# Column-window mask of the neighbourhood attention: compact table, its loading, its broadcast over rows and its waits

A Trainium2 kernel in raw Bass, reviewed for correctness before it was run.

## The reference

~~~python
import jax, jax.numpy as jnp
from jax import lax
import numpy as np
D_MODEL = 1024
BATCH = 1
SEQ = 128
DEPTH = 1
DEC_BATCH = 1
DEC_SEQ = 512
PAST_LEN = 256
GRID_W = 64
GLA_HEADS = 4
GLA_DK = 64
GLA_DV = 128
GLA_QK = GLA_HEADS * GLA_DK
GLA_V = GLA_HEADS * GLA_DV
GLA_LOWRANK = 16
GLA_GATE_NORM = 16.0
GLA_CHUNK = 64
NA_HEADS = 8
NA_HD = 64
NA_W = NA_HEADS * NA_HD
NA_WIN_ROWS = 8
NA_WIN_COLS = 16
D_FF = 2816
CONV_W = 3
EPS = 1e-6
Q_BLOCK = 128
IN_SIZES = (GLA_QK, GLA_QK, GLA_V, GLA_V, GLA_LOWRANK, GLA_LOWRANK, NA_W, NA_W, NA_W, D_MODEL, D_MODEL)
D_IN = sum(IN_SIZES)
kernel_name = 'hybrid_gla_natten_prefix_dit_step'
def rmsnorm(x, g):
    xf = x.astype(jnp.float32)
    y = xf * lax.rsqrt(jnp.mean(xf * xf, axis=-1, keepdims=True) + EPS)
    return (y * g.astype(jnp.float32)).astype(x.dtype)
def ada_mod(cond, w, b):
    m = (jax.nn.silu(cond) @ w + b)[:, None, :]
    return jnp.split(m, 6, axis=-1)
def split_in(u):
    idx = np.cumsum(IN_SIZES)[:-1].tolist()
    return jnp.split(u, idx, axis=-1)
def gla_scan(q, k, v, log_a, s0):
    B, T, H, DK = q.shape
    DV = v.shape[-1]
    C = GLA_CHUNK
    N = T // C
    f32 = jnp.float32
    qc = q.astype(f32).reshape(B, N, C, H, DK)
    kc = k.astype(f32).reshape(B, N, C, H, DK)
    vc = v.astype(f32).reshape(B, N, C, H, DV)
    bc = jnp.cumsum(log_a.astype(f32).reshape(B, N, C, H, DK), axis=2)
    b_last = bc[:, :, -1]
    causal = jnp.tril(jnp.ones((C, C), dtype=bool))[None, None, :, :, None, None]
    diff = bc[:, :, :, None] - bc[:, :, None, :]
    decay = jnp.exp(jnp.where(causal, diff, -jnp.inf))
    scores = jnp.einsum('bnthd,bnshd,bntshd->bnhts', qc, kc, decay)
    o_intra = jnp.einsum('bnhts,bnshv->bnthv', scores, vc)
    kv_chunk = jnp.einsum('bnshd,bnshv->bnhdv', kc * jnp.exp(b_last[:, :, None] - bc), vc)
    def step(s, inp):
        a_last, kv = inp
        return jnp.exp(a_last)[..., None] * s + kv, s
    s_final, s_start = lax.scan(step, s0.astype(f32),
                                (jnp.moveaxis(b_last, 1, 0), jnp.moveaxis(kv_chunk, 1, 0)))
    o_inter = jnp.einsum('bnthd,nbhdv->bnthv', qc * jnp.exp(bc), s_start)
    o = (o_intra + o_inter).reshape(B, T, H, DV)
    return o.astype(v.dtype), s_final.astype(s0.dtype)
def gla_bidir(q, k, v, la_f, la_b, s0_f, s0_b):
    o_f, s_f = gla_scan(q, k, v, la_f, s0_f)
    flip = lambda a: jnp.flip(a, axis=1)
    o_b, s_b = gla_scan(flip(q), flip(k), flip(v), flip(la_b), s0_b)
    return o_f + flip(o_b), s_f, s_b
def ctx_attention(q, k, v):
    B, L, H, HD = q.shape
    nb = L // Q_BLOCK
    qb = jnp.moveaxis(q.reshape(B, nb, Q_BLOCK, H, HD), 1, 0)
    def one(qblk):
        s = jnp.einsum('bqhd,bkhd->bhqk', qblk, k).astype(jnp.float32) * (HD ** -0.5)
        p = jax.nn.softmax(s, axis=-1)
        return jnp.einsum('bhqk,bkhd->bqhd', p.astype(v.dtype), v)
    o = lax.map(one, qb)
    return jnp.moveaxis(o, 0, 1).reshape(B, L, H, HD)
def na_latent_attention(q, k, v, k_ctx, v_ctx, rpb):
    B, T, H, HD = q.shape
    rows = T // GRID_W
    wr = min(NA_WIN_ROWS, rows)
    wc = NA_WIN_COLS
    scale = HD ** -0.5
    qg = q.reshape(B, rows, GRID_W, H, HD)
    kg = k.reshape(B, rows, GRID_W, H, HD)
    vg = v.reshape(B, rows, GRID_W, H, HD)
    r = jnp.arange(rows)
    row_start = jnp.clip(r - wr // 2, 0, rows - wr)
    key_rows = row_start[:, None] + jnp.arange(wr)[None, :]
    k_rows = kg[:, key_rows]
    v_rows = vg[:, key_rows]
    s_loc = jnp.einsum('brqhd,brikhd->bhrqik', qg, k_rows).astype(jnp.float32) * scale
    cidx = jnp.arange(GRID_W)
    col_start = jnp.clip(cidx - wc // 2, 0, GRID_W - wc)
    in_win = (cidx[None, :] >= col_start[:, None]) & (cidx[None, :] < col_start[:, None] + wc)
    dr_idx = key_rows - r[:, None] + NA_WIN_ROWS - 1
    dc_idx = jnp.clip(cidx[None, :] - cidx[:, None], -(wc - 1), wc - 1) + NA_WIN_COLS - 1
    bias = rpb.astype(jnp.float32)[:, dr_idx[:, None, :, None], dc_idx[None, :, None, :]]
    s_loc = jnp.where(in_win[None, None, None, :, None, :], s_loc + bias[None], -jnp.inf)
    n_loc = wr * GRID_W
    s_ctx = jnp.einsum('brqhd,blhd->bhrql', qg, k_ctx).astype(jnp.float32) * scale
    s = jnp.concatenate([s_loc.reshape(B, H, rows, GRID_W, n_loc), s_ctx], axis=-1)
    p = jax.nn.softmax(s, axis=-1).astype(v.dtype)
    p_loc = p[..., :n_loc].reshape(B, H, rows, GRID_W, wr, GRID_W)
    p_ctx = p[..., n_loc:]
    o = (jnp.einsum('bhrqik,brikhd->brqhd', p_loc, v_rows)
         + jnp.einsum('bhrql,blhd->brqhd', p_ctx, v_ctx))
    return o.reshape(B, T, H, HD)
def conv_ffn(h, w_up, w_conv, b_conv, w_down):
    u = h @ w_up
    ch = u.shape[-1]
    u = lax.conv_general_dilated(u, w_conv[:, None, :], window_strides=(1,),
                                 padding=((CONV_W // 2, CONV_W // 2),),
                                 dimension_numbers=('NWC', 'WIO', 'NWC'),
                                 feature_group_count=ch) + b_conv
    a, g = jnp.split(u, 2, axis=-1)
    return (a * jax.nn.silu(g)) @ w_down
def block(x, cond, lp, ctx=None):
    (w_ada, b_ada, g_mix, w_in, w_af, b_af, w_ab, b_ab, g_gla, g_qn, g_kn, rpb,
     w_gla_o, w_na_o, w_out, g_ffn, w_up, w_conv, b_conv, w_down) = lp
    B, T, _ = x.shape
    sh1, sc1, gt1, sh2, sc2, gt2 = ada_mod(cond, w_ada, b_ada)
    h = rmsnorm(x, g_mix) * (1 + sc1) + sh1
    gq, gk, gv, gr, zf, zb, nq, nk, nv, m_gla, m_na = split_in(h @ w_in)
    q = gq.reshape(B, T, GLA_HEADS, GLA_DK) * (GLA_DK ** -0.5)
    k = gk.reshape(B, T, GLA_HEADS, GLA_DK)
    v = gv.reshape(B, T, GLA_HEADS, GLA_DV)
    la_f = (jax.nn.log_sigmoid((zf @ w_af + b_af).astype(jnp.float32)) / GLA_GATE_NORM).reshape(B, T, GLA_HEADS, GLA_DK)
    la_b = (jax.nn.log_sigmoid((zb @ w_ab + b_ab).astype(jnp.float32)) / GLA_GATE_NORM).reshape(B, T, GLA_HEADS, GLA_DK)
    if ctx is None:
        s0_f = jnp.zeros((B, GLA_HEADS, GLA_DK, GLA_DV), x.dtype)
        s0_b = s0_f
    else:
        k_ctx, v_ctx, s0_f, s0_b = ctx
    o_gla, s_f, s_b = gla_bidir(q, k, v, la_f, la_b, s0_f, s0_b)
    b_gla = (rmsnorm(o_gla, g_gla).reshape(B, T, GLA_V) * jax.nn.silu(gr)) @ w_gla_o
    qn = rmsnorm(nq.reshape(B, T, NA_HEADS, NA_HD), g_qn)
    kn = rmsnorm(nk.reshape(B, T, NA_HEADS, NA_HD), g_kn)
    vn = nv.reshape(B, T, NA_HEADS, NA_HD)
    if ctx is None:
        o_na = ctx_attention(qn, kn, vn)
    else:
        o_na = na_latent_attention(qn, kn, vn, k_ctx, v_ctx, rpb)
    b_na = o_na.reshape(B, T, NA_W) @ w_na_o
    mix = (jax.nn.sigmoid(m_gla) * b_gla + jax.nn.sigmoid(m_na) * b_na) @ w_out
    x = x + gt1 * mix
    h2 = rmsnorm(x, g_ffn) * (1 + sc2) + sh2
    x = x + gt2 * conv_ffn(h2, w_up, w_conv, b_conv, w_down)
    return x, (kn, vn, s_f, s_b)
def setup_inputs(seed: int = 0) -> dict:
    key = jax.random.key(seed)
    ks = jax.random.split(key, 28)
    nrm = lambda kk, shape, s=1.0: jax.random.normal(kk, shape, jnp.float32) * s
    gain = lambda kk, shape: 1.0 + 0.02 * jax.random.normal(kk, shape, jnp.float32)
    L = DEPTH
    return {
        'x_prompt': nrm(ks[0], (BATCH, SEQ, D_MODEL)),
        'x_sample': nrm(ks[1], (DEC_BATCH, DEC_SEQ, D_MODEL)),
        'c': nrm(ks[2], (DEC_BATCH, D_MODEL)),
        'cache_na_k': nrm(ks[3], (DEC_BATCH, L, PAST_LEN, NA_HEADS, NA_HD)),
        'cache_na_v': nrm(ks[4], (DEC_BATCH, L, PAST_LEN, NA_HEADS, NA_HD)),
        'state_gla_fwd': nrm(ks[5], (DEC_BATCH, L, GLA_HEADS, GLA_DK, GLA_DV), 2.0),
        'state_gla_bwd': nrm(ks[6], (DEC_BATCH, L, GLA_HEADS, GLA_DK, GLA_DV), 2.0),
        'c_ctx': nrm(ks[7], (D_MODEL,)),
        'w_ada': nrm(ks[8], (L, D_MODEL, 6 * D_MODEL), 0.3 * D_MODEL ** -0.5),
        'b_ada': nrm(ks[9], (L, 6 * D_MODEL), 0.02),
        'g_norm_mix': gain(ks[10], (L, D_MODEL)),
        'w_in': nrm(ks[11], (L, D_MODEL, D_IN), D_MODEL ** -0.5),
        'w_alpha_fwd': nrm(ks[12], (L, GLA_LOWRANK, GLA_QK), GLA_LOWRANK ** -0.5),
        'b_alpha_fwd': nrm(ks[13], (L, GLA_QK), 0.1),
        'w_alpha_bwd': nrm(ks[14], (L, GLA_LOWRANK, GLA_QK), GLA_LOWRANK ** -0.5),
        'b_alpha_bwd': nrm(ks[15], (L, GLA_QK), 0.1),
        'g_gla_norm': gain(ks[16], (L, GLA_DV)),
        'g_q_norm': gain(ks[17], (L, NA_HD)),
        'g_k_norm': gain(ks[18], (L, NA_HD)),
        'rpb': nrm(ks[19], (L, NA_HEADS, 2 * NA_WIN_ROWS - 1, 2 * NA_WIN_COLS - 1), 0.1),
        'w_gla_o': nrm(ks[20], (L, GLA_V, D_MODEL), GLA_V ** -0.5),
        'w_na_o': nrm(ks[21], (L, NA_W, D_MODEL), NA_W ** -0.5),
        'w_out': nrm(ks[22], (L, D_MODEL, D_MODEL), D_MODEL ** -0.5),
        'g_norm_ffn': gain(ks[23], (L, D_MODEL)),
        'w_up': nrm(ks[24], (L, D_MODEL, 2 * D_FF), D_MODEL ** -0.5),
        'w_conv': nrm(ks[25], (L, CONV_W, 2 * D_FF), CONV_W ** -0.5),
        'b_conv': nrm(ks[26], (L, 2 * D_FF), 0.02),
        'w_down': nrm(ks[27], (L, D_FF, D_MODEL), D_FF ** -0.5),
    }
def reference(x_prompt, x_sample, c, cache_na_k, cache_na_v, state_gla_fwd, state_gla_bwd,
              c_ctx, w_ada, b_ada, g_norm_mix, w_in, w_alpha_fwd, b_alpha_fwd, w_alpha_bwd,
              b_alpha_bwd, g_gla_norm, g_q_norm, g_k_norm, rpb, w_gla_o, w_na_o, w_out,
              g_norm_ffn, w_up, w_conv, b_conv, w_down):
    xp = x_prompt
    xs = x_sample
    cond_ctx = c_ctx[None, :]
    new_k, new_v, new_sf, new_sb = [], [], [], []
    for l in range(DEPTH):
        lp = (w_ada[l], b_ada[l], g_norm_mix[l], w_in[l], w_alpha_fwd[l], b_alpha_fwd[l],
              w_alpha_bwd[l], b_alpha_bwd[l], g_gla_norm[l], g_q_norm[l], g_k_norm[l], rpb[l],
              w_gla_o[l], w_na_o[l], w_out[l], g_norm_ffn[l], w_up[l], w_conv[l], b_conv[l], w_down[l])
        xp, (kc, vc, sf, sb) = block(xp, cond_ctx, lp)
        new_k.append(kc)
        new_v.append(vc)
        new_sf.append(sf)
        new_sb.append(sb)
        xs, _ = block(xs, c, lp, (cache_na_k[:, l], cache_na_v[:, l], state_gla_fwd[:, l], state_gla_bwd[:, l]))
    new_cache_na_k = jnp.stack(new_k, axis=1)
    new_cache_na_v = jnp.stack(new_v, axis=1)
    new_state_gla_fwd = jnp.stack(new_sf, axis=1)
    new_state_gla_bwd = jnp.stack(new_sb, axis=1)
    return (xp, xs, new_cache_na_k, new_cache_na_v, new_state_gla_fwd, new_state_gla_bwd)
_drawn_inputs = setup_inputs
def setup_inputs(seed=0):
    import zlib
    import numpy as np
    out = dict(_drawn_inputs(seed))
    spreads = {}
    factors = {'cache_na_k': 8.0,
     'cache_na_v': 7.984,
     'state_gla_fwd': 8.0,
     'state_gla_bwd': 8.0,
     'g_gla_norm': 37.787,
     'g_q_norm': 8.0,
     'g_k_norm': 8.049,
     'rpb': 8.0,
     'w_na_o': 2.776,
     'g_norm_ffn': 8.0,
     'b_conv': 8.0}
    for name, (base, spread) in spreads.items():
        noise = np.random.default_rng([zlib.crc32(name.encode()), seed]).standard_normal(out[name].shape)
        drawn = base * np.exp(spread * noise) if base else spread * noise
        out[name] = __import__('jax').numpy.asarray(drawn.astype(out[name].dtype))
    for name, factor in factors.items():
        out[name] = (out[name] * factor).astype(out[name].dtype)
    return out
~~~

## The kernel before

This version passed the check below.

Parts that the change does not touch are left out, as marked.

~~~python
from contextlib import ExitStack
import concourse.bass as bass
from concourse import mybir
P = 128
F32 = mybir.dt.float32
F32R = mybir.dt.float32r
U8 = mybir.dt.uint8
I32 = mybir.dt.int32
ACT = mybir.ActivationFunctionType
ALU = mybir.AluOpType
AX = mybir.AxisListType
D = 1024
NK = D // P
SAMPLE, CONTEXT = 512, 128
TOK = SAMPLE + CONTEXT
NT = TOK // P
HALF = TOK // 2
BANK = 512
PAST = 256
GH, DK, DV = 4, 64, 128
NH, HD = 8, 64
GRID_W, ROWS = 64, 8
GC = 16
WR, WC = 8, 16
D_FF = 2816
NF = D_FF // P
EPS = 1e-6
MASKED = -8e30
IN_Z = 1536
IN_NA, IN_MGLA, IN_MNA = 1568, 3104, 4128
C_Z = 0
C_GLA = 1
C_NA = C_GLA + 12
C_MG = C_NA + 12
C_POST = C_MG + 8
C_OUT = C_POST + 16
C_UP = C_OUT + 8
N_PLAIN = 2
C_WIN = C_UP + 2 * N_PLAIN
H_DOWN = C_WIN + 7 * (NF - N_PLAIN)
L_DOWN = C_WIN + 6 * (NF - N_PLAIN)
N_DOWN = NF
def in_order(cycle, cycles, first=1):
    seen = {}
    for c in cycles:
# ... lines 46 to 49 left out
CYCLES = range(N_PLAIN - 1, NF + 1)
PRODUCTS = in_order([("P1", 0), ("P5", 0), ("P6", 0), ("P7", 0), ("P4", 0), ("P3", 0), ("P2", 0)], CYCLES)
HIGHS = in_order([("A12", 0), ("A11", -1), ("S1", -1), ("S2", -1), ("S3", -1), ("A22", -1), ("S4", -1)], CYCLES)
LOWS = in_order([("A12", 0), ("A11", -1), ("S1", -1), ("S3", -1), ("A22", -1), ("S4", -1)], CYCLES)
SUMS = in_order([("S2", -1), ("S4", -1)], CYCLES)
POOLED = in_order([("S1", -1), ("S3", -1)], CYCLES, 2 + 1)
ADDED = in_order([("C11", 1), ("U2", 0), ("U3", 0), ("U4", 0), ("C22", 0), ("C21", 0), ("C12", 0)], CYCLES)
LAST_READ = {"P5": "C22", "P6": "U2", "P3": "C12", "P7": "U3", "P2": "C11", "P4": "C21"}
OF = {"P1": "A11", "P2": "A12", "P3": "S4", "P4": "A22", "P5": "S1", "P6": "S2", "P7": "S3"}
ADA_FIRST = 16
ADA_GROUPS = 4
# ... lines 61 to 63 left out
OUT_BANK = {(0, 0): ("PJ", 0), (1, 0): ("PJ", 1), (2, 0): ("PA", 2), (0, 1): ("PA", 3), (1, 1): ("PJ", 2), (2, 1): ("PJ", 3),
            (3, 0): ("PA", 0), (3, 1): ("PA", 1), (4, 0): ("PJ", 1), (4, 1): ("PJ", 3)}
DOWN_BANK = {(0, 0): ("PA", 0), (1, 0): ("PA", 1), (2, 0): ("PA", 2), (3, 0): ("PA", 3), (4, 0): ("PJ", 0),
             (0, 1): ("PJ", 1), (1, 1): ("PJ", 2), (2, 1): ("PJ", 3), (3, 1): ("PA", 0), (4, 1): ("PA", 1)}
OUT_ORDER = [(0, 0), (1, 0), (2, 0), (0, 1), (1, 1), (2, 1), (3, 0), (4, 0), (3, 1), (4, 1)]
DOWN_ORDER = [(t, c) for c in range(2) for t in range(5)]
KEYS = [(0, 256), (64, 0), (192, 0), (256, 512)]
NEAR = 2 * P
NV_TILES = [0, 128, 256, 384, 512, 64, 192, 320]
GATE_K = [(0, 0, 3), (0, 3, 5), (0, 5, 8), (1, 0, 4), (1, 4, 8)]
N_LEVEL = 8
def hybrid_dit_step(nc, x_prompt, x_sample, c, cache_k, cache_v, state_f, state_b, c_ctx, w_ada, b_ada,
# ... lines 76 to 78 left out
    with ExitStack() as ctx:
# ... lines 80 to 82 left out
        def sem(name):
            return ctx.enter_context(nc.semaphore(name))
# ... lines 85 to 94 left out
        RAW = 3712
# ... lines 96 to 98 left out
        H = RAW + 24576
        h_hi = at("h_hi", H, [NK, TOK], F32R)
        h_lo = at("h_lo", H + 20480, [NK, TOK], F32R)
        R = H + 40960
        x_rows = at("x_rows", R + 25600, [NT, D])
        ada = [at(f"ada{g}", o, [NK, 4 * P]) for g, o in enumerate((H, R + 0, R + 46080, R + 62464))]
        mod_rows = at("mod_rows", R + 91232, [4, P])
        x_sq2 = at("x_sq2", R + 93280, [D])
        xT = at("xT", R + 107616, [NK, TOK])
        x_sq = at("x_sq", R + 87136, [D])
        h_t = at("h_t", R + 25600, [2, TOK])
        x_ss = at("x_ss", R + 99424, [NT])
        x_rs = at("x_rs", R + 99456, [NT])
        offset = at("offset", R + 99488, [NK])
        cond32 = at("cond32", R + 101376, [NK, 32])
        cond_sig = at("cond_sig", R + 102400, [2 * NK])
        cond = at("cond", R + 102464, [2, NK])
        rpb_rows = at("rpb_rows", R + 5120, [NH, ROWS, 31])
        rpb_wide = at("rpb_wide", R + 128096, [NH, ROWS, 48])
        vec_rows = at("vec_rows", R + 104000, [3, P])
        kc_tok = at("kc_tok", R + 13312, [2, NH * HD])
        third_hi = at("third_hi", R + 78848, [8, P], F32R)
        third_lo = at("third_lo", R + 82944, [8, P], F32R)
        window = at("window", R + 0, [3 * NEAR])
        level_mask = at("level_mask", R + 3584, [N_LEVEL, P], U8)
        bias8 = at("bias8", R + 5120, [NH, 384])
        kcT = at("kcT", R + 17408, [4, PAST])
        vc = at("vc", R + 21504, [2, NH * HD])
        nqk = at("nqk", R + 25600, [8, TOK])
        nv_tok = at("nv_tok", R + 46080, [NT, NH * HD])
        nv_between = [at(f"nv_between{n}", R + o, [NH * HD]) for n, o in enumerate((64512, 3072, 132192))]
        v_tok = at("v_tok", R + 56320, [NT, GH * DV])
        lvl = at("lvl", R + 66560, [2, 4, TOK])
        lvl2 = at("lvl2", R + 46080, [4, TOK])
        la_e = at("la_e", R + 66560, [4, TOK])
        la_m = at("la_m", R + 76800, [4, TOK])
        Y = at("Y", R + 87040, [4, NT, P + 1])
        U = at("U", R + 97376, [12, TOK])
        A = at("A", R + 107616, [2, NT, 2, P])
        kt = at("kt", R + 97376, [2, NT, 256])
        S = at("S", R + 87040, [2, 4, 2, DV])
        nvraw = at("nvraw", R + 128096, [4, TOK])
# ... lines 141 to 181 left out
        U_LEN = 648
# ... lines 183 to 227 left out
        PJ = ctx.enter_context(nc.psum_tensor("PJ", [P, 4 * BANK], F32))
        PA = ctx.enter_context(nc.psum_tensor("PA", [P, 4 * BANK], F32))
# ... lines 230 to 317 left out
        def _(sp):
            def chunk(slot, n, src, col, free, k=8, src2=None):
                if free is not None:
                    sp.wait_ge(lo_done, free)
                    sp.sem_inc(slot_freed, 1)
                if src2 is None:
                    sp.dma_start(wraw[:, slot, 0:4, :], src[:, n:n + 4, bass.ds(col, P)]).then_inc(raw_in[slot], 16)
                    sp.dma_start(wraw[:, slot, 4:k, :], src[:, n + 4:n + k, bass.ds(col, P)]).then_inc(raw_in[slot], 16)
                else:
                    sp.dma_start(wraw[:, slot, 0:4, :], src[:, 0:4, bass.ds(col, P)]).then_inc(raw_in[slot], 16)
                    sp.dma_start(wraw[:, slot, 4:8, :], src2[:, 0:4, bass.ds(col, P)]).then_inc(raw_in[slot], 16)
            def ada_piece(at_, q):
                return w_ada_v[:, 2 * q:2 * q + 2, at_:at_ + 4 * P] if isinstance(at_, int) else \
                    w_ada_v[:, 2 * q:2 * q + 2, bass.ds(at_, 4 * P)]
            sp.dma_start(ident[:, :], tables[:, 0:128]).then_inc(tab_in, 16)
            for n in range(2):
                sp.dma_start(x_rows[:, 2 * n:2 * n + 2, :], xs_v[:, 2 * n:2 * n + 2, :]).then_inc(x_in[n], 16)
            sp.dma_start(x_rows[:, NT - 1, :], x_prompt[0]).then_inc(x_in[2], 16)
            def ada_group(g):
                for part in range(2):
                    at_ = part * D + g * 256
                    sp.dma_start(ada[g][:, :, part * 256:part * 256 + 256], w_ada_v[:, :, at_:at_ + 256]).then_inc(ada_in[g], 16)
            chunk(0, 0, w_in_v, IN_Z, None)
            ada_group(0)
            chunk(1, 0, w_in_v, 0, None)
            ada_group(1)
            chunk(0, 0, w_in_v, P, 1)
            ada_group(2)
            ada_group(3)
            sp.dma_start(ones[:, :], tables[:, 128:256]).then_inc(ones_in, 16)
            sp.dma_start(blk64[:, :], tables[:, 256:384]).then_inc(ones_in, 16)
            chunk(1, 0, w_in_v, 2 * P, 2)
            with sp.Fori(0, 4) as i:
                chunk(0, 0, w_in_v, i * 256 + 384, i * 2 + 3)
                chunk(1, 0, w_in_v, i * 256 + 512, i * 2 + 4)
            chunk(0, 0, w_in_v, 11 * P, 11)
            with sp.Fori(0, 10) as i:
                chunk(1, 0, w_in_v, i * 256 + IN_NA, i * 2 + C_NA - 1)
                chunk(0, 0, w_in_v, i * 256 + (IN_NA + 128), i * 2 + C_NA)
            chunk(1, 0, w_in_v, IN_MNA, C_POST - 1)
            chunk(0, 0, w_go_v, 0, C_POST, src2=w_no_v)
            chunk(1, 0, w_in_v, IN_MNA + P, C_POST + 1)
            sp.wait_ge(nvt_cp, len(NV_TILES))
            sp.wait_ge(pv_cp, 20)
            sp.wait_ge(ko_ps, 1)
            sp.wait_ge(nv_stored, 16)
            def ada_rest_piece(a, at_):
                sp.dma_start(ada_rest[:, a, :, :], ada_piece(at_, a)).then_inc(ada_in[a], 16)
            for a in range(4):
                ada_rest_piece(a, ADA_FIRST * P)
            sp.wait_ge(rows_zero, 1)
# ... lines 369 to 382 left out
            merge_loads(NK - 2, last=True)
            def wide_chunk(g, n, src, after, slot):
                c, q = n // (src.shape[1] // 2), n % (src.shape[1] // 2)
                if after:
# ... lines 387 to 404 left out
            for j in range(N_PLAIN, NF):
# ... lines 406 to 415 left out
                for at_, names in ((j * P, ("A11", "A12")), (j * P + D_FF, ("A21", "A22"))):
                    for half, name in enumerate(names):
                        sp.dma_start(raw_part(j, name), w_up_v[:, 4 * half:4 * half + 4, at_:at_ + P]).then_inc(pair_in[j % 2], 16)
            for n in range(1, N_DOWN):
                if n < 3:
# ... lines 421 to 423 left out
        def _(pool):
# ... lines 425 to 441 left out
            for q in range(ROWS):
                src = rpb[0, :, ROWS - 1 - q:2 * ROWS - 1 - q, :].unsqueeze(0).to_broadcast([GC, NH, ROWS, 31])
                pool.dma_start(rpb_rows[q:q + ROWS * (GC - 1) + 1:ROWS, :, :, :], src).then_inc(rpb_in, 16)
            lo(1, 4)
            lo(0, 5)
            for q in range(GC):
                if q == 0:
                    pool.wait_ge(rpb_in, 16 * ROWS)
                pool.dma_start(rpb_wide[q * ROWS:(q + 1) * ROWS, :, :, q + 1:q + 32], rpb_rows[q * ROWS:(q + 1) * ROWS, :, :, :])\
                    .then_inc(rpb_in, 16)
# ... lines 452 to 454 left out
            lo(1, 10)
            pool.wait_ge(rpb_in, 16 * (ROWS + GC))
            pool.wait_ge(kct_ps, 1)
            for o in range(3):
                ins = pool.tensor_scalar(bias8[:, :, o * P:(o + 1) * P].rearrange("p h (c r) -> p h r c", r=ROWS),
                                         rpb_wide[:, :, :, o * GC:(o + 1) * GC], 8.0, None, ALU.mult)
                if o < 2:
                    lo(o, o + 11)
            ins.then_inc(bias8_set, 1)
            lo(0, 13)
            with pool.Fori(0, 6) as i:
                lo(1, i * 2 + C_NA + 1)
                lo(0, i * 2 + C_NA + 2)
            lo(1, C_MG + 1)
            lo(0, C_MG + 2)
            pool.wait_ge(tile_freed, C_NA + 8)
            pool.wait_ge(o_ps, 6)
            for n in range(4):
                pool.tensor_tensor(qk_rs[n][:, 1, :], nqk[:, 4 + n, :], nqk[:, 4 + n, :], ALU.mult).then_inc(sqk_set, 1)
            pool.wait_ge(bias8_set, 1)
            pool.wait_ge(mask_in, 32)
            pool.wait_ge(nvt_ps, len(NV_TILES))
            def table(j, lo_at, n, src):
                for r in range(2):
                    ins = pool.tensor_tensor(bias[:, r, lo_at:lo_at + n], bias8[:, 2 * j + r, src:src + n],
                                             window[:, lo_at:lo_at + n], ALU.add)
                ins.then_inc(bias_set, 1)
            def lo_in_parts(slot, ready):
                pool.wait_ge(hi_done, ready)
                for k in range(0, NK, 2):
                    ins = pool.tensor_tensor(wlo[:, slot, k:k + 2, :], wraw[:, slot, k:k + 2, :],
                                             whi[:, slot, k:k + 2, :].bitcast(F32), ALU.subtract)
                ins.then_inc(lo_done, 1)
            for j in range(4):
                if j:
                    pool.wait_ge(sc_mx, 10 * j - 8)
                table(j, NEAR, NEAR, P)
                if j:
                    lo_in_parts(1, j * 2 + C_MG + 1)
                    pool.wait_ge(sc_mx, 10 * j - 4)
                else:
                    pool.wait_ge(nqk_set, 2)
                table(j, 0, NEAR, P // 2)
                if j:
                    pool.wait_ge(sc_mx, 10 * j - 2)
                table(j, 2 * NEAR, NEAR, 0)
                if j:
                    lo_in_parts(0, j * 2 + C_MG + 2)
            with pool.Fori(0, NK) as j:
                lo(1, j * 2 + C_POST + 1)
                lo(0, j * 2 + C_POST + 2)
            lo(1, C_OUT + 1)
            lo(0, C_OUT + 2)
            for n in range(2, 8):
                g = C_OUT + n
                pool.wait_ge(hi_done, g + 1)
                pool.tensor_tensor(out_w[:, n - 2, 1, :].unsqueeze(1), wraw[:, g % 2, :, :].rearrange("p k n -> p (k n)").unsqueeze(1),
                                   out_w[:, n - 2, 0, :].bitcast(F32).unsqueeze(1), ALU.subtract).then_inc(lo_done, 1)
            lo(1, C_UP + 1)
            lo(0, C_UP + 2)
            def first_tokens(k0):
                span = slice(0, 3 * P)
                for k in range(k0, k0 + 4):
                    ins = pool.tensor_tensor(h2f[:, k, span], h_hi[:, k, span].bitcast(F32), h_lo[:, k, span].bitcast(F32), ALU.add)
                ins.then_inc(pooled_set, 1)
            def pair1_low(slot):
                pool.wait_ge(hi_done, C_UP + 4 - slot)
# ... lines 522 to 553 left out
            for n in range(N_DOWN):
                if n == 0:
                    pool.wait_ge(hi_done, H_DOWN + 1)
                    for k in range(2):
                        ins = pool.tensor_tensor(wide(first_lo)[:, k, :], first_raw[k][:, :], wide(first_hi)[:, k, :].bitcast(F32),
                                                 ALU.subtract)
                    ins.then_inc(lo_done, 1)
                else:
                    lo(n % 2 ^ 1, H_DOWN + n + 1)
# ... lines 563 to 1083 left out
        def _(act):
# ... lines 1085 to 1089 left out
            def shifted(k, t_set, t, shift, hi_set):
                act.wait_ge(t_set, k + 1)
                act.activation(h_hi[:, k, 0:SAMPLE], t[:, k % 2, 0:SAMPLE], ACT.Identity, bias=shift[:, 0:1])
                act.activation(h_hi[:, k, SAMPLE:TOK], t[:, k % 2, SAMPLE:TOK], ACT.Identity, bias=shift[:, 1:2]).then_inc(hi_set, 1)
            conv = w_conv[0].rearrange("t (r n) -> t r n", n=P)
            act.dma_start(vec_rows[V_C:V_C + 8, 1, :], c[0].rearrange("(r n) -> r n", n=P)).then_inc(cvec_in, 16)
            act.dma_start(vec_rows[V_CCTX:V_CCTX + 8, 1, :], c_ctx.rearrange("(r n) -> r n", n=P)).then_inc(cvec_in, 16)
            act.dma_start(vec_rows[0:88, 1, :], conv[1:3].rearrange("t r n -> (t r) n")).then_inc(cvec_in, 16)
            for v, at_, n in ((w_conv[0, 0], V_W0, 44), (b_ada[0], V_BADA, 48), (g_mix[0], V_GMIX, 8), (g_ffn[0], V_GFFN, 8),
                              (b_af[0], V_BAF, 2), (b_ab[0], V_BAB, 2), (g_gla[0], V_GGLA, 1)):
                act.dma_start(vec_rows[at_:at_ + n, 0, :], v.rearrange("(r n) -> r n", n=P)).then_inc(vec_in, 16)
            act.dma_start(vec_rows[0:44, 2, :], b_conv[0].rearrange("(r n) -> r n", n=P)).then_inc(vec_in, 16)
            for v, at_, o in ((g_q[0], V_GQ, 0), (g_k[0], V_GK, 0), (g_q[0], V_GQ, 64), (g_k[0], V_GK, 64)):
                act.dma_start(vec_rows[at_:at_ + 1, 0, o:o + HD], v.rearrange("(r n) -> r n", n=HD)).then_inc(vec_in, 16)
            act.wait_ge(cvec_done, 1)
            act.activation(cond_sig[:, :], vec[:, 1, V_C:V_C + 16], ACT.Sigmoid).then_inc(cond_sg, 1)
# ... lines 1106 to 1113 left out
            act.wait_ge(x_sq2d, 3)
            act.activation(x_rs[:, :], x_ss[:, :], ACT.Ln, bias=eps[:, :], scale=1.0 / D).then_inc(rs_ln, 1)
            act.wait_ge(rs_ln, 1)
            act.activation(x_rs[:, :], x_rs[:, :], ACT.Exp, scale=-0.5).then_inc(rs_done, 1)
            act.wait_ge(raw_in[0], 32)
            act.activation(fourfold(whi), first_rows(wraw), ACT.Copy).then_inc(hi_done, 1)
            for t in (0, 1, 3):
                if t == 3:
                    hi(1, 1)
                act.wait_ge(xt_ps, t + 1)
                act.activation(xT[:, :, t * P:(t + 1) * P], x_bank(t).rearrange("p (f n) -> p f n", n=P), ACT.Copy)\
                   .then_inc(xt_cp_act, 1)
            for k in range(NK):
                act.wait_ge(ht_set, k + 1)
                act.activation(h_hi[:, k, :], h_t[:, k % 2, :], ACT.Copy).then_inc(hhi_set, 1)
                if k == 1:
                    act.wait_ge(raw_in[0], 64)
                    act.activation(third_hi[:, :, :], wraw[:, 0, :, :], ACT.Copy).then_inc(hi_done, 1)
                if k == 3:
                    act.dma_start(window[:, :], tables[:, 384:384 + 3 * NEAR]).then_inc(mask_in, 16)
                    act.dma_start(level_mask[:, :, :].bitcast(I32), level_masks).then_inc(mask_in, 16)
            def gla_tile(n, slot, loaded):
                hi(slot, loaded)
                act.activation(by_half(U[:, n - 1, :]), halves(PA if n == 2 else PJ, slot), ACT.Copy).then_inc(tile_freed, 1)
            def log_gates(d):
                for m in (2 * d, 2 * d + 1):
                    act.wait_ge(la_ps, m + 1)
                    act.activation(by_half(la_e[:, m, :]), halves(PA, m % 2), ACT.Abs,
                                   bias=vec[:, 0, V_BAF + m:V_BAF + m + 1]).then_inc(la_abs, 1)
                for m in (2 * d, 2 * d + 1):
                    act.wait_ge(la_abs, m + 1)
                    act.activation(la_e[:, m, :], la_e[:, m, :], ACT.Exp, scale=-1.0).then_inc(la_exp, 1)
                    act.wait_ge(la_exp, m + 1)
                    act.activation(la_e[:, m, :], la_e[:, m, :], ACT.Ln, bias=one[:, :]).then_inc(la_ln, 1)
            act.wait_ge(tile_ready, 1)
            gla_tile(1, 1, 2)
            act.wait_ge(tile_ready, 2)
            act.activation(by_half(z[0:64, :]), halves(PJ, 0)[0:64], ACT.Copy).then_inc(tile_freed, 1)
# ... lines 1152 to 1213 left out
            def gla_rms(hd):
                act.wait_ge(og_st, hd + 1)
                act.activation(by_half(og_rs[:, :]), halves(PA, 0), ACT.Ln, bias=eps[:, :], scale=1.0 / DV).then_inc(og_ln, 1)
                act.wait_ge(og_ln, hd + 1)
                act.activation(og_rs[:, :], og_rs[:, :], ACT.Exp, scale=-0.5).then_inc(og_rsd, 1)
# ... lines 1219 to 1221 left out
            def qk_ln(n):
                act.wait_ge(sq_ps, n + 1)
                act.activation(qk_rs[n][:, :, :].rearrange("p x (b n) -> p (x b) n", b=2),
                               (PA if n == 1 else PJ)[:, :].rearrange("p (b n) -> p b n", b=4)[:, :, 0:HALF], ACT.Ln,
                               bias=eps[:, :], scale=1.0 / HD).then_inc(sq_ln, 1)
            def qk_exp(n):
                act.wait_ge(sq_ln, n + 1)
# ... lines 1229 to 1240 left out
            def values_out(s):
# ... lines 1242 to 1248 left out
                if i < 4:
                    act.activation(ona[:, 0:SAMPLE].rearrange("p (r g c) -> p g r c", g=4, c=GC)[:, i],
                                   o.rearrange("p (c r) -> p r c", r=ROWS), ACT.Copy).then_inc(pv_cp, 1)
                else:
                    act.activation(ona[:, SAMPLE:TOK], o, ACT.Copy).then_inc(pv_cp, 1)
# ... lines 1254 to 1500 left out
        def _(dve):
# ... lines 1502 to 1537 left out
            dve.scalar_tensor_tensor(out=offset[:, :], in0=vec[:, 0, V_BADA + NK:V_BADA + 2 * NK], scalar=1.0,
                                     in1=vec[:, 0, V_GMIX:V_GMIX + NK], op0=ALU.add, op1=ALU.mult).then_inc(cvec_done, 1)
            for t in (2, 4):
                dve.wait_ge(xt_ps, t + 1)
                dve.tensor_copy(xT[:, :, t * P:(t + 1) * P], x_bank(t).rearrange("p (f n) -> p f n", n=P)).then_inc(xt_cp_dve, 1)
            def modulation_of(g):
# ... lines 1544 to 1546 left out
                dve.tensor_tensor(mod[:, NK + f:NK + f + 2, :], columns[:, 2:4, :],
                                  bc(vec[:, 0, V_GMIX + f:V_GMIX + f + 2].unsqueeze(2), [P, 2, 2]), ALU.mult).then_inc(mod_set, 1)
                dve.tensor_tensor(mod[:, f:f + 2, :], columns[:, 0:2, :],
                                  bc(vec[:, 0, V_BADA + f:V_BADA + f + 2].unsqueeze(2), [P, 2, 2]), ALU.add).then_inc(mod_set, 1)
                dve.wait_ge(mod_set, 2 * g + 1)
                dve.wait_ge(cvec_done, 2)
                dve.tensor_tensor(a1[:, f:f + 2, :], mod[:, NK + f:NK + f + 2, :], bc(offset[:, f:f + 2].unsqueeze(2), [P, 2, 2]),
                                  ALU.add).then_inc(a1_set, 1)
            def low_part(k):
                dve.wait_ge(hhi_set, k + 1)
                dve.tensor_tensor(h_lo[:, k, :], h_t[:, k % 2, :], h_hi[:, k, :].bitcast(F32), ALU.subtract).then_inc(hlo_set, 1)
            for g in range(ADA_GROUPS):
# ... lines 1559 to 1564 left out
                for k in (2 * g, 2 * g + 1):
                    if k >= 2:
                        dve.wait_ge(hlo_set, k - 1)
                    for r, cols in enumerate((slice(0, SAMPLE), slice(SAMPLE, TOK))):
                        ins = dve.tensor_scalar(h_t[:, k % 2, cols], xT[:, k, cols], a1[:, k, r:r + 1], mod[:, k, r:r + 1],
                                                ALU.mult, ALU.add)
                    ins.then_inc(ht_set, 1)
                low_part(2 * g)
                low_part(2 * g + 1)
            def modulated(src, rs, t, sc_, sh, t_set, hi_set, lo_set):
                def low(k):
                    dve.wait_ge(hi_set, k + 1)
                    for r, cols in enumerate((slice(0, SAMPLE), slice(SAMPLE, TOK))):
                        ins = dve.scalar_tensor_tensor(out=h_lo[:, k, cols], in0=t[:, k % 2, cols], scalar=sh(k, r),
                                                       in1=h_hi[:, k, cols].bitcast(F32), op0=ALU.add, op1=ALU.subtract)
                    ins.then_inc(lo_set, 1)
                for k in range(NK):
                    if k >= 2:
                        dve.wait_ge(lo_set, k - 1)
                    for r, cols in enumerate((slice(0, SAMPLE), slice(SAMPLE, TOK))):
                        ins = dve.scalar_tensor_tensor(out=t[:, k % 2, cols], in0=src[:, k, cols], scalar=sc_[:, k, r:r + 1],
                                                       in1=rs[:, cols], op0=ALU.mult, op1=ALU.mult)
                    ins.then_inc(t_set, 1)
                    if k >= 1:
                        low(k - 1)
# ... lines 1590 to 1592 left out
            for m in range(4):
                dve.wait_ge(la_abs, m + 1)
                dve.tensor_scalar(by_half(la_m[:, m, :]), halves(PA, m % 2), vec[:, 0, V_BAF + m:V_BAF + m + 1], 0.0,
                                  ALU.add, ALU.min).then_inc(la_min, 1)
            dve.wait_ge(ones_in, 32)
            for m in range(4):
# ... lines 1599 to 1602 left out
                for t in range(NT):
                    ins = dve.tensor_tensor_scan(Y[:, m, t, 1:P + 1], ones[:, :], la_m[:, m, t * P:(t + 1) * P], 0.0,
                                                 ALU.mult, ALU.add)
                ins.then_inc(la_sum, 1)
            dve.wait_ge(tile_freed, 3)
            dve.tensor_scalar(U[:, 0:2, :], U[:, 0:2, :], DK ** -0.5, None, ALU.mult).then_inc(q_scaled, 1)
# ... lines 1609 to 1612 left out
            def args(n):
# ... lines 1614 to 1617 left out
                if n < N_LEVEL:
                    w = 64 >> (n - 1)
                    pairs = P // (2 * w)
                    sh = [P, 2 * NT, pairs, w]
                    def tokens(y, first):
                        return y[:, :, first:first + P].rearrange("p m (a b c) -> p m a b c", b=2, c=w)[:, :, :, 0, :]
                    def border(y):
# ... lines 1625 to 1627 left out
                    k = lv[:, 2:4, :].rearrange("p d (t a b c) -> p (d t) a b c", t=NT, b=2, c=w)
                    def later(y, first):
                        if pairs == 1:
                            return y[:, :, first:first + w].unsqueeze(2)
# ... lines 1632 to 1649 left out
            def score_copy(n):
                for g, t0 in enumerate((0, 2, 4)):
                    for r in range(2):
                        nt = min(2, NT - t0)
                        dve.wait_ge(lv_ps, 6 * n + 2 * g + r + 1)
                        dve.copy_predicated(
                            A[:, r, t0:t0 + nt, :, :].rearrange("p t d n -> p (t d) n"),
                            bc(level_mask[:, n, :].unsqueeze(1), [P, 2 * nt, P]),
                            level_bank(2 * g + r)[:, 0:nt * 256].rearrange("p (m n) -> p m n", n=P)).then_inc(lv_cp, 1)
            dve.tensor_scalar(level_of(0)[:, 0:2, :], U[:, 0:2, :], 2.0, None, ALU.mult)
            dve.tensor_copy(level_of(0)[:, 2:4, :], U[:, 2:4, :]).then_inc(lv_set, 1)
            args(1)
            args(2)
            for t in range(NT):
                dve.wait_ge(vt_ps, t + 1)
                dve.tensor_copy(v_tok[:, t, :], level_bank(t % 4)).then_inc(lv_cp, 1)
            decayed(1)
            decayed(2)
            dve.wait_ge(mask_in, 32)
            for n in range(N_LEVEL):
                score_copy(n)
                if n:
                    decayed(n + 2)
                if n + 3 < N_LEVEL + 2:
                    args(n + 3)
            dve.wait_ge(lv_set, N_LEVEL + 2)
            for d in range(2):
                for g, t0 in enumerate((0, 2, 4)):
                    nt = min(2, NT - t0)
                    dve.wait_ge(kt_ps, 3 * d + g + 1)
                    dve.tensor_copy(kt[:, d, t0:t0 + nt, :].rearrange("p t n -> p (t n)"),
                                    key_bank(3 * d + g)[:, 0:nt * 256]).then_inc(lv_cp, 1)
            dve.wait_ge(s0_in, 32)
            dve.wait_ge(decay_set, 1)
            for s in range(3):
                for d in range(2):
                    dve.wait_ge(kv_ps, s + 1)
# ... lines 1687 to 1689 left out
                    for dt in range(2):
                        o = s * BANK + d * 256 + dt * P
                        dve.scalar_tensor_tensor(out=S[:, d, nxt, dt, :], in0=S[:, d, cur, dt, :],
                                                 scalar=decay[:, 2 * d + dt, cur:cur + 1], in1=PA[:, o:o + P],
                                                 op0=ALU.mult, op1=ALU.add).then_inc(s_set, 1)
            dve.wait_ge(kv_ps, 4)
            dve.tensor_copy(s_out[:, :, :, :].rearrange("p a b n -> p (a b n)"), PA[:, 3 * BANK:4 * BANK]).then_inc(s_copied, 1)
# ... lines 1697 to 1720 left out
            def weights(s):
# ... lines 1722 to 1727 left out
                for r in range(2):
                    ins = dve.tensor_scalar(sc[:, s % 2, r, 0:n], sc[:, s % 2, r, 0:n], rin[:, s % 2, r:r + 1], None, ALU.mult)
                ins.then_inc(weight_set, 1)
            for s in range(22):
                i = s % 5
                if 1 <= s <= 20:
                    weights(s - 1)
                if s < 20:
# ... lines 1736 to 1740 left out
                    for r in range(2):
                        m = slice(r, r + 1)
                        if i < 4:
# ... lines 1744 to 1746 left out
                            dve.tensor_tensor_reduce(sc[:, s % 2, r, 0:NEAR], PA[:, r * BANK:r * BANK + NEAR], bias[:, r, b0:b0 + NEAR],
                                                     HD ** -0.5, -3e38, ALU.add, ALU.max, mx_loc[:, s % 2, m]).then_inc(sc_mx, 1)
                            dve.wait_ge(sc_mx, 2 * s + r + 1)
                            dve.tensor_scalar(nmx[:, s % 2, m], mx_loc[:, s % 2, m], mx_ctx[:, s % 2, m], -1.0, ALU.max, ALU.mult)\
# ... lines 1751 to 1781 left out
            with dve.Fori(0, NK) as j:
# ... lines 1783 to 1785 left out
                dve.tensor_tensor(rows_all[:, bass.ds(j, 1), :], PA[:, 1024:1024 + P].unsqueeze(1), rows_all[:, bass.ds(j, 1), :],
                                  ALU.add).then_inc(rows_kept, 1)
                dve.tensor_copy(rest_rows[:, :], PA[:, 1024:1024 + P]).then_inc(ada2_rows, 1)
                dve.wait_ge(mixlo_set, j)
# ... lines 1790 to 1801 left out
                dve.wait_ge(t2_set, j + 1)
                dve.tensor_tensor(t1[:, :], t1[:, :], t2[:, :], ALU.add).then_inc(mixf_set, 1)
                dve.wait_ge(mixhi_set, j + 1)
                dve.tensor_tensor(mix_lo[:, bass.ds(j, 1), :], t1[:, :].unsqueeze(1),
# ... lines 1806 to 1811 left out
            dve.wait_ge(ada2_cp, NK)
            dve.tensor_scalar(a2[:, :, :], mod[:, 4 * NK:5 * NK, :], 1.0, None, ALU.add).then_inc(mod_all, 1)
            dve.wait_ge(mod_all, 1)
            dve.tensor_tensor(a2[:, :, :], a2[:, :, :], bc(vec[:, 0, V_GFFN:V_GFFN + NK].unsqueeze(2), [P, NK, 2]),
# ... lines 1816 to 1823 left out
            def residual(e, done, bank, t, c, rows, tmp, out_set):
# ... lines 1825 to 1827 left out
                x_ = x2[:, t, c * 512:(c + 1) * 512]
                dve.tensor_tensor(x_, x_, tmp, ALU.add).then_inc(out_set, 1)
            def out_residual(e):
                dve.wait_ge(out_ps, e + 1)
# ... lines 1832 to 1879 left out
            for k in range(NK):
                dve.wait_ge(x2_tr, NK + k // 2 + 1)
                o = (2 * BANK, 3 * BANK, 0, BANK)[k // 2] + k % 2 * 256
                for v, cols in second:
                    ins = dve.tensor_scalar(h2f[:, k, cols], PA[:, o + v * P:o + (v + 1) * P], a2[:, k, v:v + 1],
                                            mod[:, 3 * NK + k, v:v + 1], ALU.mult, ALU.add)
                ins.then_inc(h2t_set, 1)
                if k:
                    far_low(k - 1)
# ... lines 1889 to 1891 left out
            n = TOK + 1
            def tap(s, col):
                return vec[:, s, col:col + 1]
            def conv(j, b):
# ... lines 1896 to 1898 left out
                dve.scalar_tensor_tensor(out=conv_ps, in0=u[:, 0:n], scalar=tap(0, j + V_W0 + first), in1=conv_ps,
                                         op0=ALU.mult, op1=ALU.add).then_inc(conv_step, 1)
                dve.wait_ge(conv_step, done + 1)
                dve.scalar_tensor_tensor(out=conv_ps, in0=u[:, 2:2 + n], scalar=tap(1, j + V_W2 + first), in1=conv_ps,
                                         op0=ALU.mult, op1=ALU.add).then_inc(conv_step, 1)
            def gate_product(j):
                dve.wait_ge(silu_set, j + 1)
# ... lines 1906 to 1942 left out
            def near_sum(name, j, part, x, out):
# ... lines 1944 to 1948 left out
                if ADDED[name, j] > 1:
                    dve.wait_ge(add_set, ADDED[name, j] - 1)
                dve.tensor_tensor(out, x, ps, ALU.add).then_inc(add_set, 1)
            def far_sum(name, j, part, x, u):
                ps = bank_of(part, j)
                dve.wait_ge(add_set, ADDED[name, j] - 1)
                n0 = SAMPLE - HALF
                dve.tensor_tensor(u[:, 1 + HALF:1 + SAMPLE], x[:, 0:n0], ps[:, 0:n0], ALU.add)
                dve.tensor_tensor(u[:, 2 + SAMPLE:2 + TOK], x[:, n0:HALF], ps[:, n0:HALF], ALU.add).then_inc(add_set, 1)
            def t_set(n, out, x, y):
                dve.tensor_tensor(out, x, y, ALU.subtract).then_inc(h2t_set, 1)
# ... lines 1960 to 2031 left out
                dve.wait_ge(dn_done, e + 1)
                if e >= 2:
                    dve.wait_ge(y_set, e - 1)
                residual(e, 2 * NT, DOWN_BANK[DOWN_ORDER[e]], *DOWN_ORDER[e], g2_rows,
                         down_diag[:, e % 2, :, :].rearrange("p a n -> p (a n)"), y_set)
_INS = ["x_prompt", "x_sample", "c", "cache_na_k", "cache_na_v", "state_gla_fwd", "state_gla_bwd", "c_ctx", "w_ada",
        "b_ada", "g_norm_mix", "w_in", "w_alpha_fwd", "b_alpha_fwd", "w_alpha_bwd", "b_alpha_bwd", "g_gla_norm",
        "g_q_norm", "g_k_norm", "rpb", "w_gla_o", "w_na_o", "w_out", "g_norm_ffn", "w_up", "w_conv", "b_conv", "w_down"]
_OUTS = [(1, CONTEXT, D), (1, SAMPLE, D), (1, 1, CONTEXT, NH, HD), (1, 1, CONTEXT, NH, HD),
         (1, 1, GH, DK, DV), (1, 1, GH, DK, DV)]
def constant_tables():
    import numpy as np
    p = np.arange(P)
    tables = np.zeros((P, 384 + 896 + 2), np.float32)
    tables[:, 0:128] = np.eye(P)
    tables[:, 128:256] = 1
    tables[:, 256:384] = p[:, None] // HD == p[None, :] // HD
    tables[:, 1280:1282] = p[:, None] % 2 == np.arange(2)[None, :]
    col = p // ROWS
    col32 = np.arange(NEAR) // ROWS
    for at_, first, k_first in ((384, GC, GC // 2), (384 + NEAR, 0, 0), (384 + 2 * NEAR, 3 * GC, 2 * GC)):
        q = first + col[:, None]
        k = k_first + col32[None, :]
        start = np.clip(q - WC // 2, 0, GRID_W - WC)
        tables[:, at_:at_ + NEAR] = np.where((k >= start) & (k < start + WC), 0, MASKED)
    masks = np.zeros((P, N_LEVEL, P), np.uint8)
    masks[:, 0, :] = np.eye(P)
    for n in range(1, N_LEVEL):
        w = 64 >> (n - 1)
        b = p // w
        masks[:, n, :] = (b[:, None] // 2 == b[None, :] // 2) & (b[:, None] != b[None, :])
    return tables, masks.view(np.int32)
def kernel(**inputs):
    import numpy as _np
    import concourse.bacc as _bacc
    from concourse import mybir as _mybir
    from concourse.bass_utils import run_bass_kernel_spmd as _run
    nc = _bacc.Bacc("TRN2", target_bir_lowering=False, num_devices=1)
    arrays, args = {}, []
    def add(name, a):
        arrays[f"in_{name}_dram"] = a
        args.append(nc.dram_tensor(f"in_{name}_dram", a.shape, _mybir.dt.from_np(a.dtype), kind="ExternalInput").ap())
    for name in _INS:
# ... lines 2075 to 2077 left out
    for i, shape in enumerate(_OUTS):
        args.append(nc.dram_tensor(f"out_{i}_dram", shape, F32, kind="ExternalOutput").ap())
# ... lines 2080 to 2083 left out
~~~

## The change

The mask saying which key columns lie in a query's window does not depend on the key row, so `window` need only hold one value per key column. The change shrinks it from `[3 * NEAR]` to `[7 * GC]` per partition and loads it with eight strided DMAs from SP, so ACT keeps only the `level_mask` load. GpSimd then adds it to `bias8` with a zero-step broadcast over the eight rows. The host table is rebuilt to match, with a query column and key columns per block.

~~~diff
--- before.py
+++ after.py
@@ -118,9 +118,9 @@
         vec_rows = at("vec_rows", R + 104000, [3, P])
         kc_tok = at("kc_tok", R + 13312, [2, NH * HD])
         third_hi = at("third_hi", R + 78848, [8, P], F32R)
         third_lo = at("third_lo", R + 82944, [8, P], F32R)
-        window = at("window", R + 0, [3 * NEAR])
+        window = at("window", R + 0, [7 * GC])
         level_mask = at("level_mask", R + 3584, [N_LEVEL, P], U8)
         bias8 = at("bias8", R + 5120, [NH, 384])
         kcT = at("kcT", R + 17408, [4, PAST])
         vc = at("vc", R + 21504, [2, NH * HD])
@@ -346,8 +346,12 @@
             ada_group(3)
             sp.dma_start(ones[:, :], tables[:, 128:256]).then_inc(ones_in, 16)
             sp.dma_start(blk64[:, :], tables[:, 256:384]).then_inc(ones_in, 16)
             chunk(1, 0, w_in_v, 2 * P, 2)
+            by_column = tables[:, 384:384 + 7 * P].rearrange("p (m n) -> p m n", n=P)[:, :, 0:GC]
+            for r in range(ROWS):
+                sp.dma_start(window[r:r + ROWS * (GC - 1) + 1:ROWS, :].rearrange("p (m c) -> p m c", c=GC),
+                             by_column[r * GC:(r + 1) * GC]).then_inc(mask_in, 16)
             with sp.Fori(0, 4) as i:
                 chunk(0, 0, w_in_v, i * 256 + 384, i * 2 + 3)
                 chunk(1, 0, w_in_v, i * 256 + 512, i * 2 + 4)
             chunk(0, 0, w_in_v, 11 * P, 11)
@@ -471,14 +475,15 @@
             pool.wait_ge(o_ps, 6)
             for n in range(4):
                 pool.tensor_tensor(qk_rs[n][:, 1, :], nqk[:, 4 + n, :], nqk[:, 4 + n, :], ALU.mult).then_inc(sqk_set, 1)
             pool.wait_ge(bias8_set, 1)
-            pool.wait_ge(mask_in, 32)
+            pool.wait_ge(mask_in, 16 * (ROWS + 1))
             pool.wait_ge(nvt_ps, len(NV_TILES))
-            def table(j, lo_at, n, src):
+            def table(j, lo_at, src, col):
                 for r in range(2):
-                    ins = pool.tensor_tensor(bias[:, r, lo_at:lo_at + n], bias8[:, 2 * j + r, src:src + n],
-                                             window[:, lo_at:lo_at + n], ALU.add)
+                    ins = pool.tensor_tensor(bias[:, r, lo_at:lo_at + NEAR].rearrange("p (c r) -> p c r", r=ROWS),
+                                             bias8[:, 2 * j + r, src:src + NEAR].rearrange("p (c r) -> p c r", r=ROWS),
+                                             window[:, col:col + 2 * GC].unsqueeze(2).to_broadcast([P, 2 * GC, ROWS]), ALU.add)
                 ins.then_inc(bias_set, 1)
             def lo_in_parts(slot, ready):
                 pool.wait_ge(hi_done, ready)
                 for k in range(0, NK, 2):
@@ -487,18 +492,18 @@
                 ins.then_inc(lo_done, 1)
             for j in range(4):
                 if j:
                     pool.wait_ge(sc_mx, 10 * j - 8)
-                table(j, NEAR, NEAR, P)
+                table(j, NEAR, P, 3 * GC)
                 if j:
                     lo_in_parts(1, j * 2 + C_MG + 1)
                     pool.wait_ge(sc_mx, 10 * j - 4)
                 else:
                     pool.wait_ge(nqk_set, 2)
-                table(j, 0, NEAR, P // 2)
+                table(j, 0, P // 2, GC // 2)
                 if j:
                     pool.wait_ge(sc_mx, 10 * j - 2)
-                table(j, 2 * NEAR, NEAR, 0)
+                table(j, 2 * NEAR, 0, 5 * GC)
                 if j:
                     lo_in_parts(0, j * 2 + C_MG + 2)
             with pool.Fori(0, NK) as j:
                 lo(1, j * 2 + C_POST + 1)
@@ -1129,9 +1134,8 @@
                 if k == 1:
                     act.wait_ge(raw_in[0], 64)
                     act.activation(third_hi[:, :, :], wraw[:, 0, :, :], ACT.Copy).then_inc(hi_done, 1)
                 if k == 3:
-                    act.dma_start(window[:, :], tables[:, 384:384 + 3 * NEAR]).then_inc(mask_in, 16)
                     act.dma_start(level_mask[:, :, :].bitcast(I32), level_masks).then_inc(mask_in, 16)
             def gla_tile(n, slot, loaded):
                 hi(slot, loaded)
                 act.activation(by_half(U[:, n - 1, :]), halves(PA if n == 2 else PJ, slot), ACT.Copy).then_inc(tile_freed, 1)
@@ -1664,9 +1668,9 @@
                 dve.wait_ge(vt_ps, t + 1)
                 dve.tensor_copy(v_tok[:, t, :], level_bank(t % 4)).then_inc(lv_cp, 1)
             decayed(1)
             decayed(2)
-            dve.wait_ge(mask_in, 32)
+            dve.wait_ge(mask_in, 16 * (ROWS + 1))
             for n in range(N_LEVEL):
                 score_copy(n)
                 if n:
                     decayed(n + 2)
@@ -2046,15 +2050,15 @@
     tables[:, 0:128] = np.eye(P)
     tables[:, 128:256] = 1
     tables[:, 256:384] = p[:, None] // HD == p[None, :] // HD
     tables[:, 1280:1282] = p[:, None] % 2 == np.arange(2)[None, :]
-    col = p // ROWS
-    col32 = np.arange(NEAR) // ROWS
-    for at_, first, k_first in ((384, GC, GC // 2), (384 + NEAR, 0, 0), (384 + 2 * NEAR, 3 * GC, 2 * GC)):
-        q = first + col[:, None]
-        k = k_first + col32[None, :]
-        start = np.clip(q - WC // 2, 0, GRID_W - WC)
-        tables[:, at_:at_ + NEAR] = np.where((k >= start) & (k < start + WC), 0, MASKED)
+    col = p % GC
+    for at_, first, group, offsets in ((384, 1, None, (-1, 0, 1)), (768, 0, 0, (0, 1)), (1024, 3, 3, (-1, 0))):
+        for n, o in enumerate(offsets):
+            q = first * GC + col[:, None]
+            k = (first + o) * GC + col[None, :]
+            start = np.clip(q - WC // 2, 0, GRID_W - WC)
+            tables[:, at_ + n * P:at_ + (n + 1) * P] = np.where((k >= start) & (k < start + WC), 0, MASKED)
     masks = np.zeros((P, N_LEVEL, P), np.uint8)
     masks[:, 0, :] = np.eye(P)
     for n in range(1, N_LEVEL):
         w = 64 >> (n - 1)
~~~

## The check

The check is the build for the chip, then a run in the instruction-level simulator with its race detector on. The run must end, and the outputs must be finite and agree with the reference within bounds. The ways it can end:

A. it passes
B. a data race: two accesses to the same memory (SBUF, PSUM or DRAM) that nothing orders, a PSUM bank conflict among them
C. a semaphore race: a wait that different increments can meet, or an increment or clear that is not ordered with a wait and can change what the wait sees
D. deadlock or hang: instructions wait on each other for ever, whether the build finds the cycle, the simulator stops, or the run times out
E. NaN or inf turns up in an output or on the way
F. wrong values: finite, but they differ from the reference by more than the check allows
G. a read of memory that was never written or still holds another tile's data, or an access out of bounds
H. the build refuses the kernel: no space, an operand or instruction that the hardware rules do not allow, or a check of the builder such as low-precision accumulation
I. the chip stops the program with an error

## The review, before the run

**Layout of the table.** Host row `r*16+c` has query column `c`, since `col = p % GC`. The DMA for `r` sends rows `r*16 .. r*16+15` to partitions `r, r+8, ..., r+120`. Partition `p` therefore holds query column `p // 8`, as the old table did. Safe.

**Column blocks.** The blocks start at 384, 768 and 1024, so they are m = 0..2, 3..4 and 5..6, ending at 1280.
- `table(j, 0, P // 2, GC // 2)` reads columns 8..39, which are keys 8..39 for queries 16..31. The old `k_first` was 8.
- `table(j, NEAR, P, 3 * GC)` gives keys 0..31 for group 0.
- `table(j, 2 * NEAR, 0, 5 * GC)` gives keys 32..63 for group 3.

All three match the old tables. `"p (c r) -> p c r"` with r = 8 gives `[P, 32, 8]`, the shape of the broadcast, and agrees with the old `np.arange(NEAR) // ROWS`.

**Operands.** A partition step of 8 in an SBUF DMA destination is already used for `rpb_rows`. The zero step is on a source. The last column range read ends at 80+32 = 112, the tile's width. Safe.

**Semaphore `mask_in`.** Eight SP DMAs and one ACT DMA add 9*16 = 144. Both visible waits ask for `16 * (ROWS + 1)` = 144, the full total. No partial count can satisfy either one, and there is no deadlock: neither load waits for a `mask_in` reader.

**The memory under `window`.** This deserves the least trust. `window` is at R+0 and now spans R+0..R+448. `ada[1]` is also at R+0, `[NK, 4 * P]` fp32, so R+0..R+16384 on all partitions. `ada_group(1)` writes it from SP and the modulation matmuls of group 1 read it. The window bytes lie on columns 0..111 of its k = 0 rows.

In the old code ACT issued the load at `if k == 3`, after `act.wait_ge(ht_set, k + 1)`. `ht_set` at 4 means DVE has modulated k = 3. That is in group g = 1 and needs `modulation_of(1)`, hence the group 1 matmuls. So the old load came after both the arrival and the reading of `ada[1]`. `level_mask`, at R+3584 and also inside `ada[1]`, keeps that place.

The new DMAs follow `chunk(1, 0, w_in_v, 2 * P, 2)` on SP, whose only wait is `lo_done` at 2. Tracing that back:
- The second low part needs the second `hi_done`, from ACT's `hi(1, 1)` in the transpose loop at `t == 3`.
- `hi(1, 1)` needs slot 1's raw weights, issued before `ada_group(1)`, and ACT's earlier waits, up to `xt_ps` at 2.
- ACT has not yet waited on `ht_set` at all.

SP itself never waits on `ada_in[1]`, `mod_set` or `ht_set` here. Even `lo_done` at 3 would be short for the PE reads of `ada[1]`, because the `ht_set` value that ACT waits for before `third_hi` is 2, which is group 0.

Two pairs are thus unordered: the `ada_group(1)` DMA write against the window DMA write, and the PE reads of `ada[1]` against the window write. Sharing SP's queue is no fence. The Trainium skill's page on DMA (DMA: Bandwidth & Descriptors) says that a later DMA may finish its write before an earlier one and that only the completion semaphore orders them. The queue cannot order the PE reads in any case.

An edge could still hide in omitted code. GpSimd's `rpb_rows` DMAs at R+5120 also overwrite `ada[1]`, so GpSimd should wait for group 1 somewhere before them. They stand before `lo(1, 4)`, after the first three low parts, so the guard most naturally follows the second low part. PE could also run group 1 before the second x transpose. The load order, with x first and `ada_group(1)` much later, makes that unlikely.

**Later reuse.** The tile only shrinks at the same base, so later tenants of R+0 stay ordered as before. `nv_between` at R+3072 is untouched.

**Numerics.** The mask values and the sum are unchanged. If the overlap did corrupt data, it would be modulation weights or mask values, but the detector should report the unordered accesses first.

Chances: A 13%, B 79%, C 1%, D 1%, E 1%, F 2%, G 1%, H 2%, I 0%.

Forecast: B.

## The result

The version failed with a data race.

~~~text
RaceCondition: Single-core race (core 0)
WRITE(window_86) without proper synchronization with prior op WRITE(ada1_66) that updates ada_in1 to 16, but this WRITE only waited on ada_in1 >= 0. Both are SDMA packets (numbered per (queue, engine) ring, over the whole run, in the order their producers registered them): prior is packets on HWDGE queue of SP (qSPDynamicHW) engines 0,1,2,3,4,5,6,7,8,9,10,11,12,13,14,15 (#10 on engine 0); current is packets on HWDGE queue of SP (qSPDynamicHW) engines 0,1,2,3,4,5,6,7,8,9,10,11,12,13,14,15 (#22 on engine 0): the two DMAs spray these bytes over their engines differently (or the simulator does not [cut]
Prior Instruction I-190 :  SP DMACopy out=[dt.float32@ada1_66_set:[[4096, 128], [512, 8], [1, 256]]] in=[dt.float32@in_w_ada_dram_set+256:[[6144, 128], [786432, 8], [1, 256]]] queue=qSPDynamicHW mode=Copy oob_is_err=True cce_op=AluOpType.bypass single_packet=False ant_dge_precooked=True  update:S[ada_in1]+=16
Current Instruction I-206 :  SP DMACopy out=[dt.float32@window_86_set:[[896, 16], [16, 7], [1, 16]]] in=[dt.float32@in_tables_dram_set+384:[[1282, 16], [128, 7], [1, 16]]] queue=qSPDynamicHW mode=Copy oob_is_err=True cce_op=AluOpType.bypass single_packet=False ant_dge_precooked=False  update:S[mask_in]+=16
~~~

## The repair

A later version passed the same check. Against the failing version:

~~~diff
--- before.py
+++ after.py
@@ -341,18 +341,19 @@
             ada_group(0)
             chunk(1, 0, w_in_v, 0, None)
             ada_group(1)
             chunk(0, 0, w_in_v, P, 1)
             ada_group(2)
             ada_group(3)
             sp.dma_start(ones[:, :], tables[:, 128:256]).then_inc(ones_in, 16)
             sp.dma_start(blk64[:, :], tables[:, 256:384]).then_inc(ones_in, 16)
             chunk(1, 0, w_in_v, 2 * P, 2)
+            sp.wait_ge(ada_ps, 2)
             by_column = tables[:, 384:384 + 7 * P].rearrange("p (m n) -> p m n", n=P)[:, :, 0:GC]
             for r in range(ROWS):
                 sp.dma_start(window[r:r + ROWS * (GC - 1) + 1:ROWS, :].rearrange("p (m c) -> p m c", c=GC),
                              by_column[r * GC:(r + 1) * GC]).then_inc(mask_in, 16)
             with sp.Fori(0, 4) as i:
                 chunk(0, 0, w_in_v, i * 256 + 384, i * 2 + 3)
                 chunk(1, 0, w_in_v, i * 256 + 512, i * 2 + 4)
             chunk(0, 0, w_in_v, 11 * P, 11)
             with sp.Fori(0, 10) as i:
~~~

## Why

**The fault.** `window` and `ada[1]` share an address. The tile is `at("window", R + 0, [7 * GC])`, and the list for `ada` gives group 1 the offset `R + 0`. The window's 448 bytes per partition lie on columns 0..111 of the k = 0 row of `ada[1]`. The first half of `ada_group(1)`, part 0, writes columns 0..255 of each row and so covers them. Part 1 writes columns 256..511 and does not.

The change moved the window's load from ACT to a place on SP where it can run earlier. On ACT it stood under `if k == 3`, after `act.wait_ge(ht_set, k + 1)`. The fourth increment of `ht_set` comes from DVE at g = 1, k = 3, after group 1's modulation. Part of that chain is in lines left out, but the old version passed with the detector on.

On SP, the eight window DMAs follow `chunk(1, 0, w_in_v, 2 * P, 2)`. Up to there SP has waited only for `lo_done` at 1 and at 2. These count split weight chunks of `w_in` and say nothing of `ada_in[1]`. The tool confirms that no chain through the lines left out supplied the edge: "this WRITE only waited on ada_in1 >= 0".

**The message.** I-190 reads `in_w_ada_dram_set+256`, which is `part * D + g * 256` with part 0 and g = 1. Its increment brings `ada_in1` to 16. I-206 writes `window_86` with a partition step of 896 = 8 * 112, on 16 partitions starting at 0, from `in_tables_dram_set+384`. That is the first trip, r = 0. The two write sets overlap on partitions 0, 8, ..., 120.

Both are on the queue of SP, and the message still finds them "without proper synchronization": the DMAs "spray these bytes over their engines differently". That sentence is cut short, so its alternative is not known. By the Trainium skill's page "DMA: Bandwidth & Descriptors", even two DMAs through one engine are not ordered in their writes; the completion semaphore is the ordering to use.

**The repair.** The one added line is `sp.wait_ge(ada_ps, 2)`, before the eight window DMAs. The lines that raise `ada_ps` are left out. By its name and the value 2, it counts groups whose modulation matmuls are finished, and those matmuls must have waited for `ada_in[1]`. On that reading the line orders the window write after both the arrival of `ada[1]` and the PE reads of it. The repaired version passed, so the detector reported neither pair as unordered.

This is a cure and not a way to quiet the check: on that reading, SP now really holds the overwrite until the old tenant is finished. The wait can also delay the weight chunks that SP issues afterwards; nothing shown measures that cost.

A wait for `ada_in[1]` at 32 would remove the reported pair, but by itself it would not order the window write after the PE reads (not run). Issuing the new window DMAs from ACT at `k == 3` should also restore the old order (not run).

**What has nothing to do with it.** The repair leaves the rebuilt host table, the column offsets in `table`, the broadcast over rows and the waits for `16 * (ROWS + 1)` unchanged, and the check passes with them.

**What is not settled.** The detector reported the first pair only, so whether it would also have objected to the PE reads in the failing version is not shown.

## On a chip

It could do harm: the Trainium skill's DMA page says that a later DMA may finish its write before an earlier one, so late `ada[1]` weights could land in the mask, or, by the code, mask values could replace weights before the matmuls read them. Whether the delay through `lo_done` would in practice be long enough to hide it is not shown.

## The review in hindsight

The review named the cause and the reported pair: "the `ada_group(1)` DMA write against the window DMA write". The deciding step was to look up the earlier tenant of `R + 0` and ask what ordered the load behind it in its old place and in its new one. It found `ht_set` at 4 on ACT, and on SP only `lo_done` at 2, which it traced back through `hi(1, 1)`. It also refused to take SP's queue as a fence.

The doubt it left, "An edge could still hide in omitted code", was fair; the tool's `ada_in1 >= 0` closes it. Its second pair, the PE reads, is consistent with the repair's choice of `ada_ps` over `ada_in[1]`, but no run shown reports it. Its clearing of the table, the offsets and the `mask_in` counts is borne out by the repaired version, which keeps them all.

## What to carry to other kernels

When a load moves to another engine or to an earlier place, list the earlier tenants of its destination bytes and find which waits ordered the load behind them in the old place. Those waits do not move with the load, so check that the new place has waits, direct or through a chain, on every reader of the old tenant and not only on its arrival. Issuing two DMAs in order from one engine does not by itself order their writes; look for a wait on the first one's completion, direct or through a chain of waits, before the second is issued.
